# A change to a kernel

A Trainium2 kernel in raw Bass. Each change is traced through the code before it is run; then its result is given, and at the end why.

## The inputs

From the reference program:

~~~python
D_MODEL = 1024
BATCH = 1
SEQ = 512
DEPTH = 2
GRID_W = 64
HEAD_DIM = 64
QBLK = 128
EPS = 1e-6
NEG_INF = -1e30
ROPE_THETA = 10000.0
A_HEADS = 4
A_WIN_R = 8
A_WIN_C = 16
A_COL_BLK = 16
A_KEY_COLS = 32
B_HEADS = 4
B_KV_HEADS = 2
B_WINDOW = 128
T5_BUCKETS = 32
T5_MAX_DIST = 128
C_HEADS = 4
C_KV_HEADS = 2
D_HEADS = 4
D_Q_LORA = 256
D_KV_LORA = 128
D_NOPE = 64
D_ROPE = 32
D_V = 64
N_BRANCH = 4
BRANCH_W = 256
D_FF = ((8 * D_MODEL + 3 * 256 - 1) // (3 * 256)) * 256
A_W = A_HEADS * HEAD_DIM
B_QW = B_HEADS * HEAD_DIM
B_KVW = B_KV_HEADS * HEAD_DIM
C_QW = C_HEADS * HEAD_DIM
C_KVW = C_KV_HEADS * HEAD_DIM
IN_SPLITS = (A_W, A_W, A_W, B_QW, B_KVW, B_KVW, C_QW, C_KVW, C_KVW,
             D_Q_LORA, D_KV_LORA, D_ROPE, N_BRANCH * D_MODEL)
IN_WIDTH = sum(IN_SPLITS)
kernel_name = 'hybrid_gated_encoder_block'
_drawn_inputs = setup_inputs
def setup_inputs(seed: int = 0) -> dict:
    key = jax.random.key(seed)
    ks = jax.random.split(key, 20)
    f32 = jnp.float32
    def nrm(k, shape, scale):
        return jax.random.normal(k, shape, f32) * scale
    def gain(k, shape):
        return 1.0 + 0.05 * jax.random.normal(k, shape, f32)
    return {
        'x': nrm(ks[0], (BATCH, SEQ, D_MODEL), 1.0),
        'w_in': nrm(ks[1], (DEPTH, D_MODEL, IN_WIDTH), D_MODEL ** -0.5),
        'a_rpb': nrm(ks[2], (DEPTH, A_HEADS, 2 * A_WIN_R - 1, 2 * A_WIN_C - 1), 0.5),
        'b_sink': nrm(ks[3], (DEPTH, B_HEADS), 1.0),
        't5_bias': nrm(ks[4], (T5_BUCKETS, B_HEADS), 0.5),
        'c_q_norm': gain(ks[5], (DEPTH, HEAD_DIM)),
        'c_k_norm': gain(ks[6], (DEPTH, HEAD_DIM)),
        'd_q_norm': gain(ks[7], (DEPTH, D_Q_LORA)),
        'd_kv_norm': gain(ks[8], (DEPTH, D_KV_LORA)),
        'd_w_q_up': nrm(ks[9], (DEPTH, D_Q_LORA, D_HEADS * (D_NOPE + D_ROPE)), D_Q_LORA ** -0.5),
        'd_w_kv_up': nrm(ks[10], (DEPTH, D_KV_LORA, D_HEADS * (D_NOPE + D_V)), D_KV_LORA ** -0.5),
        'w_branch': nrm(ks[11], (DEPTH, N_BRANCH, BRANCH_W, D_MODEL), BRANCH_W ** -0.5),
        'w_out': nrm(ks[12], (DEPTH, D_MODEL, D_MODEL), D_MODEL ** -0.5),
        'ln_pre_mix': gain(ks[13], (DEPTH, D_MODEL)),
        'ln_post_mix': gain(ks[14], (DEPTH, D_MODEL)),
        'ln_pre_ffn': gain(ks[15], (DEPTH, D_MODEL)),
        'ln_post_ffn': gain(ks[16], (DEPTH, D_MODEL)),
        'ffn_w_gu': nrm(ks[17], (DEPTH, D_MODEL, 2 * D_FF), D_MODEL ** -0.5),
        'ffn_w_down': nrm(ks[18], (DEPTH, D_FF, D_MODEL), D_FF ** -0.5),
    }
def setup_inputs(seed=0):
    import zlib
    import numpy as np
    out = dict(_drawn_inputs(seed))
    spreads = {}
    factors = {'b_sink': 8.0, 'c_q_norm': 3.47, 'c_k_norm': 3.959, 'd_q_norm': 2.903}
    for name, (base, spread) in spreads.items():
        noise = np.random.default_rng([zlib.crc32(name.encode()), seed]).standard_normal(out[name].shape)
        drawn = base * np.exp(spread * noise) if base else spread * noise
        out[name] = __import__('jax').numpy.asarray(drawn.astype(out[name].dtype))
    for name, factor in factors.items():
        out[name] = (out[name] * factor).astype(out[name].dtype)
    return out
~~~

## The kernel

This version passes the check below. Parts that the changes do not touch are left out, as marked.

~~~python
from contextlib import ExitStack
import numpy as np
import concourse.bass as bass
from concourse import mybir
ALU = mybir.AluOpType
ACT = mybir.ActivationFunctionType
AX = mybir.AxisListType
F32 = mybir.dt.float32
F32R = mybir.dt.float32r
I32 = mybir.dt.int32
P = 128
DM = 1024
KD = DM // P
S = 512
NT = S // P
L = 2
HD = 64
GRID_W, ROWS = 64, 8
# ... lines 19 to 21 left out
NEG = -1e30
QL, KVL, ROPE, DQK = 256, 128, 32, 96
ROPE_THETA = 10000.0
BR = "DABC"
W_IN_AT = dict(Aq=0, Ak=256, Av=512, Bq=768, Bkv=1024, Cq=1280, Ckv=1536, Dlat=1792, gates=2208)
# ... lines 27 to 35 stand in the diff
GU0 = OUT0 + N_OUT
DOWN0 = GU0 + N_GU
PIECES += [(f"out{j}", 2048) for j in range(N_OUT)] + [(f"gu{j}", 2048) for j in range(N_GU)]
PIECES += [(f"down{d}{h}", 1408) for d in range(KD) for h in range(2)]
# ... lines 40 to 48 stand in the diff
WORK = []
for _b in BR:
    WORK += dict(D=["Dlat0", "Dlat1", "Dlat2"] + [f"Dq{t}" for t in range(NT)] + [f"Dkv{t}" for t in range(NT)],
                 A=["Aq0", "Aq1", "Ak0", "Ak1", "Av0", "Av1"], B=["Bq0", "Bq1", "Bk", "Bv"],
                 C=["Cq0", "Cq1", "Ckv0", "Ckv1"])[_b]
    WORK += [("score", _b, h, t) for h in range(4) for t in range(NT)]
WORK_AT = {n: i for i, n in enumerate(WORK)}
N_WORK = len(WORK)
TURN = [("stat", "pre_mix"), ("spread", "pre_mix")]
for _b in BR:
    TURN += dict(D=[("latent", c) for c in range(3)] + [(x, h) for h in range(4) for x in ("Dq", "Dk")],
                 B=["Bv0", "Bv1"], C=[("C", c) for c in range(3)]).get(_b, [])
    TURN += [("prob", _b, h, k) for h in range(4) for k in range(NT)]
for _n in ("post_mix", "pre_ffn", "post_ffn"):
# ... lines 63 to 70 left out
for _b in BR:
    SPLIT += dict(D=[("latent", c) for c in range(3)] + [("V", "D", t) for t in range(NT)]
                  + [(x, h) for h in range(4) for x in ("Dq", "Dk")],
                  A=["Aq0", "Aq1", "Ak0", "Ak1"] + [("V", "A", t) for t in range(NT)],
                  B=["Bq0", "Bq1", "Bk"] + [("V", "B", t) for t in range(NT)],
                  C=[("V", "C", t) for t in range(NT)] + [("C", c) for c in range(3)])[_b]
    for _h in range(4):
        SPLIT += [("prob", _b, _h, k) for k in range(NT)]
        SPLIT += [("o", _b, _h // 2)] if _h % 2 else []
SPLIT += [("merged", d) for d in range(KD)] + [("h", "pre_ffn", d) for d in range(KD)]
ACT0 = len(SPLIT)
SPLIT += [("act", j) for j in range(KF)]
SPLIT_AT = {n: i for i, n in enumerate(SPLIT)}
N_SPLIT = len(SPLIT)
COPY = [f"Dlat{t}" for t in range(NT)] + [f"Dq{t}" for t in range(NT)] + [f"Dk{t}" for t in range(NT)] + ["Cq0", "Cq1", "Ckv0", "Ckv1"]
COPY_AT = {n: i for i, n in enumerate(COPY)}
# ... lines 87 to 110 stand in the diff
    return range(max(0, t - 1), min(NT, t + 2)) if banded(b) else range(NT)
PARAMS = {}
_at = 0
for _n, _w in (("pre_mix", 8), ("post_mix", 8), ("pre_ffn", 8), ("post_ffn", 8), ("latent", 3), ("sink", 4), ("cq", 64), ("ck", 64)):
    PARAMS[_n] = (_at, _at + _w)
    _at += _w
N_PARAM = _at
# ... lines 118 to 129 left out
def at(l, per_layer, n):
    return l * per_layer + n
def view(ap, dims):
    return bass.AP(tensor=ap.tensor, offset=ap.offset, ap=[list(ap.ap[0])] + [list(d) for d in dims])
def program(nc, stream, x_in, const_in, params_in, rpb_in, t5_in, hot_in, out):
# ... lines 135 to 139 left out
    def sb(name, shape, dt, offset):
        size = 4 * int(np.prod(shape[1:]))
        assert base + offset + size <= nc.sbuf_usable_end, (name, base + offset + size)
        return nc.alloc_sbuf_tensor_at(name, shape, dt, offset=base + offset)
    K = 1024
    x = sb("x", [P, KD, S], F32, 0)
    h_hi = sb("h_hi", [P, KD, S], F32R, 16 * K)
    h_lo = sb("h_lo", [P, KD, S], F32R, 32 * K)
    raw = sb("raw", [P, 2, 2048], F32, 48 * K)
# ... lines 149 to 156 stand in the diff
    pt_hi = sb("pt_hi", [P, 2, S], F32R, Z + 48 * K)
    pt_lo = sb("pt_lo", [P, 2, S], F32R, Z + 52 * K)
    yt = sb("yt", [P, 2, S], F32, Z + 52 * K)
    QT, KT = Z + 56 * K, Z + 72 * K
    qa_hi, qa_lo = (sb(f"qa_{n}", [P, 2, S], F32R, QT + o * K) for n, o in (("hi", 0), ("lo", 4)))
    ka_hi, ka_lo = (sb(f"ka_{n}", [P, 2, S], F32R, KT + o * K) for n, o in (("hi", 0), ("lo", 4)))
    qd_hi, qd_lo = (sb(f"qd_{n}", [P, 4, S], F32R, QT + o * K) for n, o in (("hi", 0), ("lo", 8)))
    kd_hi, kd_lo = (sb(f"kd_{n}", [P, 4, S], F32R, KT + o * K) for n, o in (("hi", 0), ("lo", 8)))
# ... lines 165 to 168 left out
    lat_hi = sb("lat_hi", [P, 3, S], F32R, KT)
    lat_lo = sb("lat_lo", [P, 3, S], F32R, KT + 6 * K)
# ... lines 171 to 181 left out
    V = Z + 88 * K
    v_hi = sb("v_hi", [P, NT, 2, 192], F32R, V)
    v_lo = sb("v_lo", [P, NT, 2, 192], F32R, V + 6 * K)
    ffn_t = sb("ffn_t", [P, 2, S], F32, V)
    ffn_g = sb("ffn_g", [P, 2, S], F32, V + 4 * K)
    r_ffn = sb("r_ffn", [P, S], F32, V + 8 * K)
# ... lines 188 to 191 left out
    tiny = sb("tiny", [P, 76], F32, at_params + (4 * N_PARAM + 31) // 32 * 32)
    r_all = sb("r_all", [P, S], F32, at_params + (4 * N_PARAM + 31) // 32 * 32 + 320)
    def scratch(name, offset):
        return dict(sq=sb(f"sq_{name}", [P, 2, S], F32, offset), sum=sb(f"sum_{name}", [P, S], F32, offset + 4 * K))
    norm_z, norm_h = scratch("z", Z + 16 * K), scratch("h", 32 * K)
# ... lines 197 to 203 stand in the diff
        a = PARAMS[name][0] + j
        return params[:, a:a + n]
    ident, mean = c("ident"), c("mean")
    negmax, sums, recip, esink, maxima = (tiny[:, 4 * i:4 * i + 4] for i in range(5))
    r_in, r_out, r_tmp = tiny[:, 0:24], tiny[:, 24:48], tiny[:, 48:72]
# ... lines 209 to 213 left out
    with ExitStack() as ctx:
# ... lines 215 to 218 left out
        main = [psum(f"main{i}") for i in range(2)]
# ... lines 220 to 229 left out
        main_done = sem("main_done")
# ... lines 231 to 241 left out
        tanh_done = sem("tanh_done")
        y_used = sem("y_used")
# ... lines 244 to 253 left out
        gate_scaled = sem("gate_scaled")
# ... lines 255 to 258 left out
        x_pool = sem("x_pool")
# ... lines 260 to 281 left out
        def _(sp):
            sp.dma_start(hot[:, :], hot_in).then_inc(t5_loaded, 16)
            sp.dma_start(t5[:, :], t5_in).then_inc(t5_loaded, 16)
            def load(l, n, slot, size):
                sp.wait_ge(piece_split, l * NP_ + n + 1)
                src = stream[bass.ds(l * NP_ + n, 1), :, 0:size].rearrange("a p c -> (a p) c")
                sp.dma_start(raw[:, slot, 0:size], src).then_inc(piece_in[slot], 16)
# ... lines 289 to 300 left out
            for d in range(0, KD, 2):
                sp.wait_ge(x_dve, at(L, N_X, X0 + min(d + 2, FFN_DVE)))
                if d + 2 > FFN_DVE:
                    sp.wait_ge(x_pool, at(L, KD, d + 2 - FFN_DVE))
# ... lines 305 to 307 left out
        def _(pool):
            pool.sem_inc(piece_split, 2)
            pool.sem_inc(x_pool, X0)
            def split(l, n, slot, size, freed):
                pool.wait_ge(piece_in[slot], l * (8 * NP_) + (n // 2 if isinstance(n, int) else n[1]) * 16 + 16)
                pool.wait_ge(*freed)
                pool.sem_inc(waited, 1)
                pool.tensor_scalar(w_hi[:, slot, 0:size], raw[:, slot, 0:size], 1.0, 0.0, ALU.mult, ALU.add).then_inc(piece_hi, 1)
                m = n if isinstance(n, int) else n[0]
                pool.wait_ge(piece_hi, l * NP_ + m + 1)
                pool.tensor_tensor(w_lo[:, slot, 0:size], raw[:, slot, 0:size], w_hi[:, slot, 0:size].bitcast(F32),
                                   ALU.subtract).then_inc(piece_split, 1)
            ends = dict(Dup=(work_done, "Dkv3"),
                        Aq=(work_done, "Aq1"), Ak=(work_done, "Ak1"), Av=(work_done, "Av1"), Bq=(work_done, "Bq1"),
                        Bkv=(work_done, "Bv"), Cq=(work_done, "Cq1"), Ckv=(work_done, "Ckv1"))
            def free_after(l, n):
                name = PIECES[n][0]
                if name == "Dlat0":
                    return lat_half, at(l, 1, 1)
                if name == "Dlat1":
                    return pv_done, at(l, 9, 1)
                if name in ends:
                    return work_done, at(l, N_WORK, WORK_AT[ends[name][1]] + 1)
# ... lines 331 to 345 stand in the diff
                for n in (DOWN0, DOWN0 + 1):
                    split(l, n, n % 2, KH * P, (main_done, at(l, N_MAIN, (n - OUT0) * 2 + WOUT0 - 2 + 1)))
                with pool.Fori(DOWN0 // 2 + 1, NP_ // 2) as i:
                    split(l, (2 * i, i), 0, KH * P, (down_half, l * KD + i - DOWN0 // 2))
                    split(l, (2 * i + 1, i), 1, KH * P, (main_done, at(l, N_MAIN, DOWNM0 + i - DOWN0 // 2 + 1)))
                for i, d in enumerate(range(FFN_DVE, KD)):
                    pool.wait_ge(scaled, at(l, 2 * KD, KD + i + 1))
                    pool.tensor_tensor(x[:, d, :], x[:, d, :], kept_h[:, d, :], ALU.add).then_inc(x_pool, 1)
        @block.tensor
        def _(pe):
            pe.sem_inc(main_done, 1)
# ... lines 357 to 359 left out
            def three(dst, a_hi, a_lo, b_hi, b_lo, first, last, **kw):
                pe.matmul(dst, a_hi, b_hi, start=first, stop=False, **kw)
                pe.matmul(dst, a_hi, b_lo, start=False, stop=False, **kw)
                return pe.matmul(dst, a_lo, b_hi, start=False, stop=last, **kw)
            def wait_piece(l, n):
                pe.wait_ge(piece_split, at(l, NP_, n + 3))
# ... lines 366 to 379 stand in the diff
                    return
                n = WORK[p]
                if n[0] == "score":
                    q = 16 * BR.index(n[1]) + 4 * n[2] + n[3]
                    pe.wait_ge(max_done if banded(n[1]) else exp_done, at(l, 64, q + 1))
                elif n in FEATURE:
                    pe.wait_ge(feature_done, at(l, len(FEATURE), FEATURE.index(n) + 1))
                elif n[:3] == "Ckv":
                    wait_split(l, ("V", "C", 2 * int(n[3]) + 1))
                elif n in COPY:
                    pe.wait_ge(copied, at(l, N_COPY, COPY_AT[n] + 1))
                elif n[:3] == "Dkv":
                    wait_split(l, ("V", "D", int(n[3])))
                elif n[:2] == "Av":
                    wait_split(l, ("V", "A", 2 * int(n[2]) + 1))
                else:
                    wait_split(l, n)
            def wait_turn(l, t):
# ... lines 398 to 401 left out
                if n[0] == "stat":
                    pe.wait_ge(factor_done, at(l, 4, NORMS.index(n[1]) + 1))
# ... lines 404 to 409 left out
                elif n in ("Bv0", "Bv1"):
                    wait_split(l, ("V", "B", 2 * int(n[2]) + 1))
                else:
                    wait_split(l, n)
            def mean_square(l, name):
# ... lines 415 to 427 left out
                else:
                    pe.wait_ge(summed, at(l, 4 * KD - 2, 2 * KD - 1 if name == "post_mix" else 4 * KD - 2))
                    tile(sc["sum"][:, :], True, False)
                    pe.wait_ge(squared, at(l, 4 * KD, KD * (NORMS.index(name) + 1)))
                    tile(sc["sq"][:, 1, :], False, True).then_inc(turn_done, 1)
            def spread(l, name):
                t = TURN_AT[("spread", name)]
                wait_turn(l, t)
                pe.wait_ge(factor_done, at(l, 4, NORMS.index(name) + 1))
                for tt in range(NT):
# ... lines 438 to 452 stand in the diff
                                   start=(s % STEPS == 0), stop=(s % STEPS == STEPS - 1))
                    if s % STEPS == STEPS - 1:
                        mm.then_inc(main_done, 1)
            def by_feature(l, name, n, col, width):
# ... lines 457 to 463 left out
            def by_token(l, name, n, tiles, col, cols, width):
                w = WORK_AT[name]
                wait_work(l, w)
                for i, t in enumerate(tiles):
                    dst = work[w % 3][:, i * cols:(i + 1) * cols]
# ... lines 469 to 489 left out
            def head(l, b, h):
# ... lines 491 to 499 left out
                def turn_prob(k):
# ... lines 501 to 503 left out
                    pe.wait_ge(prob_done, at(l, 64, 16 * BR.index(b) + 4 * h + qs[-1] + 1))
# ... lines 505 to 531 left out
                gate_steps(l, b, gate_point(b, h, 7))
                values(2)
                values(3)
                gate_steps(l, b, gate_point(b, h, 8))
            def branch_out(l, b):
# ... lines 537 to 543 stand in the diff
                            wait_split(l, ("o", b, k))
                        a = DM * k + P * d
                        mm = three(main[m % 2][:, :], w_hi[:, n % 2, a:a + P], w_lo[:, n % 2, a:a + P],
                                   o_hi[:, k, :], o_lo[:, k, :], k == 0, k == 1)
                    mm.then_inc(main_done, 1)
            with pe.Fori(0, L) as l:
                for t in range(3):
                    wait_work(l, WORK_AT[f"Dlat{t}"])
                for k in range(KD):
                    if k % 4 == 0:
                        wait_piece(l, PIECE[f"Dlat{k // 4}"])
                    wait_split(l, ("h", "pre_mix", k))
                    a, slot = N_LAT * (k % 4), k // 4
# ... lines 557 to 566 left out
                gate_steps(l, "D", 0)
                spread(l, "pre_mix")
                gate_steps(l, "D", 1)
# ... lines 570 to 572 left out
                gate_steps(l, "D", 2)
# ... lines 574 to 590 left out
                gate_steps(l, "D", 3)
# ... lines 592 to 596 left out
                        gate_steps(l, "D", 4 + 2 * h + i)
# ... lines 598 to 601 left out
                for name in ("Aq", "Ak"):
                    wait_piece(l, PIECE[name])
                    for j in range(2):
                        by_feature(l, f"{name}{j}", PIECE[name], P * j, 256)
                wait_piece(l, PIECE["Av"])
# ... lines 607 to 613 left out
                wait_piece(l, PIECE["Bq"])
                for j in range(2):
                    by_feature(l, f"Bq{j}", PIECE["Bq"], P * j, 256)
                wait_piece(l, PIECE["Bkv"])
                by_feature(l, "Bk", PIECE["Bkv"], 0, 256)
                by_feature(l, "Bv", PIECE["Bkv"], P, 256)
                pe.wait_ge(feature_done, at(l, len(FEATURE), FEATURE.index("Bv") + 1))
# ... lines 621 to 627 left out
                wait_piece(l, PIECE["Cq"])
                by_token(l, "Cq0", PIECE["Cq"], (0, 1), 0, 256, 256)
                by_token(l, "Cq1", PIECE["Cq"], (2, 3), 0, 256, 256)
                wait_piece(l, PIECE["Ckv"])
                by_token(l, "Ckv0", PIECE["Ckv"], (0, 1), 0, 256, 256)
                by_token(l, "Ckv1", PIECE["Ckv"], (2, 3), 0, 256, 256)
                gate_steps(l, "C", 0)
                for j in range(3):
                    pe.wait_ge(c_ready, at(l, 2, 1 + j // 2))
                    turn_tiles(l, ("C", j), [c_tm[:, t, P * j:P * j + P] for t in range(NT)])
                    gate_steps(l, "C", 1 + j)
                for h in range(4):
                    if h == 0:
                        wait_split(l, ("C", 2))
                    head(l, "C", h)
                branch_out(l, "C")
                with pe.Fori(0, 2) as i:
                    for s in range(2):
                        pe.wait_ge(piece_split, l * NP_ + 2 * i + (OUT0 + s + 3))
                        for j in range(2):
                            m = 2 * s + j
                            if m < 2:
                                pe.wait_ge(y_used, at(l, 4 * KD, 3 * KD + 6 + m + 1))
                            pe.wait_ge(kept_done, l * 2 * KD + 4 * i + m + 1)
                            for k in range(KD):
                                if m == 0:
                                    wait_split(l, ("merged", k))
# ... lines 655 to 657 left out
                            mm.then_inc(main_done, 1)
                mean_square(l, "post_mix")
                spread(l, "post_mix")
                def gate_up(i, s, js, ks=range(KD), first=False):
                    for j in js if ks[0] == 0 else ():
                        pe.wait_ge(ffn_up if j else ffn_scaled, l * KF + 2 * i + s + 1)
                    for k in ks:
                        if first:
                            wait_split(l, ("h", "pre_ffn", k))
                        for j in js:
# ... lines 668 to 670 left out
                            if k == KD - 1:
                                mm.then_inc(main_done, 1)
# ... lines 673 to 686 left out
                with pe.Fori(0, KD // 2) as i:
                    for d in range(2):
                        pe.wait_ge(ffn_up if d else ffn_scaled, at(l, KF, KF + 2))
                        pe.wait_ge(kept_done, l * 2 * KD + 2 * i + KD + d + 1)
                        for s in range(2):
# ... lines 692 to 698 left out
                            mm.then_inc(main_done if s else down_half, 1)
# ... lines 700 to 702 left out
        def _(act):
            splits = iter(SPLIT)
            def hi(l, name, dst, src, scale=1.0):
                assert next(splits) == name
                act.activation(dst, src, ACT.Copy, scale=scale).then_inc(hi_done, 1)
# ... lines 708 to 712 left out
            def copy(l, name, dst, src):
                assert next(copies) == name
                act.activation(dst, src, ACT.Copy).then_inc(copied, 1)
            def keep(l, name):
                i, sc, kept = NORMS.index(name), scratch_of[name], kept_of[name]
                m0 = WOUT0 if name == "post_mix" else DOWNM0
                for d in range(KD):
                    act.wait_ge(main_done, at(l, N_MAIN, m0 + d + 2))
                    if d >= 2:
                        act.wait_ge(summed, at(l, 4 * KD - 2, (KD if name == "post_mix" else 3 * KD - 1) + d - 1))
                    act.activation(sc["sq"][:, d % 2, :], main[d % 2][:, :], ACT.Square).then_inc(squared, 1)
                    act.activation(kept[:, d, :], main[d % 2][:, :], ACT.Copy, scale=param(name, d)).then_inc(kept_done, 1)
            def mixer_input(l):
                for d in range(KD):
                    act.wait_ge(x_dve, at(l, N_X, X0 + d + 1 if d < FFN_DVE else N_X))
                    if d >= FFN_DVE:
                        act.wait_ge(x_pool, at(l, KD, d - FFN_DVE + 1))
                    hi(l, ("h", "pre_mix", d), h_hi[:, d, :], x[:, d, :], param("pre_mix", d))
                    act.activation(norm_f["sq"][:, d, :], x[:, d, :], ACT.Square).then_inc(squared, 1)
            def ffn_input(l):
                for d in range(KD):
                    if d < MIX_DVE:
                        act.wait_ge(x_dve, at(l, N_X, N_X + d + 1))
                    else:
                        act.wait_ge(x_pool, at(l, KD, X0 + d - MIX_DVE + 1))
# ... lines 738 to 746 stand in the diff
                q0 = 16 * BR.index(b) + 4 * h
                for t in range(NT):
                    w = WORK_AT[("score", b, h, t)]
                    n = P * len(window(b, t))
# ... lines 751 to 753 left out
                    if b == "B":
                        e = act.activation(esink[:, t:t + 1], param("sink", h), ACT.Exp, bias=negmax[:, t:t + 1])
                    e.then_inc(exp_done, 1)
                    for n in gates_after(b, t):
                        gate_tanh(l, b, gate_point(b, h, n))
# ... lines 759 to 764 left out
                if h % 2:
                    act.wait_ge(pv_done, at(l, 9, 1 + 2 * BR.index(b) + h // 2 + 1))
                    dst, src = o_hi[:, h // 2, :], pv[:, :]
                    if b == "B":
                        dst, src = in_blocks(dst), in_sequence(src)
# ... lines 770 to 777 left out
            with act.Fori(0, L) as l:
# ... lines 779 to 792 left out
                for t in range(NT):
                    assert next(copies) == f"Dlat{t}"
                    act.activation(d_tm[:, t, :], banks[t][:, 0:N_LAT], ACT.Copy, scale=r_token[:, t:t + 1]).then_inc(copied, 1)
# ... lines 796 to 802 left out
                gate_tanh(l, "D", 1)
                gate_tanh(l, "D", 2)
# ... lines 805 to 808 left out
                for t in range(NT):
# ... lines 810 to 812 left out
                    value_parts(l, "D", t, view(kv[:, :, HD:P], [[2 * P, 2], [P, 2], [1, HD]]))
                gate_tanh(l, "D", 3)
                for h in range(4):
                    wait_turn_done(l, ("Dq", h))
# ... lines 817 to 822 stand in the diff
                    for j in range(2):
                        n = FEATURE.index(f"{name}{j}")
                        act.wait_ge(feature_done, at(l, len(FEATURE), n + 1))
                        hi(l, f"{name}{j}", dst[:, j, :], feature[:, n, :], scale)
# ... lines 827 to 832 left out
                for j in range(2):
                    wait_work_done(l, f"Av{j}")
                    for i in range(2):
                        src = work[WORK_AT[f"Av{j}"] % 3][:, 256 * i:256 * i + 256].rearrange("p (a c d) -> p a c d", a=2, c=2)
# ... lines 837 to 839 left out
                for j, (name, dst, scale) in enumerate((("Bq0", qa_hi[:, 0, :], HD ** -0.5), ("Bq1", qa_hi[:, 1, :], HD ** -0.5),
                                                        ("Bk", ka_hi[:, 0, :], 1.0))):
                    act.wait_ge(feature_done, at(l, len(FEATURE), FEATURE.index(name) + 1))
# ... lines 843 to 863 left out
                for j in range(3):
                    wait_turn_done(l, ("C", j))
# ... lines 866 to 879 left out
                with act.Fori(0, KF // 2) as i:
                    for s in range(2):
                        act.wait_ge(ffn_scaled, l * KF + 2 * i + s + 3)
                        act.activation(ffn_t[:, s, :], ffn_g[:, s, :], ACT.Tanh, scale=0.5).then_inc(ffn_tanh, 1)
# ... lines 884 to 889 left out
        def _(dve):
# ... lines 891 to 904 left out
            def lo(l, name, dst, src, part, scale=None, after=None):
                assert next(splits) == name
                dve.wait_ge(hi_done, at(l, N_SPLIT, SPLIT_AT[after or name] + 1))
                if scale is None:
                    dve.tensor_tensor(dst, src, part.bitcast(F32), ALU.subtract).then_inc(lo_done, 1)
                else:
                    dve.scalar_tensor_tensor(out=dst, in0=src, scalar=scale, in1=part.bitcast(F32),
                                             op0=ALU.mult, op1=ALU.subtract).then_inc(lo_done, 1)
            def feature_tile(l, name, in_order=False):
                n = FEATURE.index(name)
                dve.wait_ge(work_done, at(l, N_WORK, WORK_AT[name] + 1))
                dst, src, factors = feature[:, n % 4, :], work[WORK_AT[name] % 3][:, :], r_all[:, :]
                if in_order:
# ... lines 918 to 929 stand in the diff
                for i in range(3):
                    step(l, dve.tensor_tensor(t, y, y, ALU.mult))
                    step(l, dve.scalar_tensor_tensor(out=t, in0=t, scalar=-0.5, in1=v, op0=ALU.mult, op1=ALU.mult))
                    e = dve.scalar_tensor_tensor(out=y, in0=t, scalar=1.5, in1=y, op0=ALU.add, op1=ALU.mult)
                    if i == 2 and last is not None:
                        e.then_inc(last, 1)
                    else:
                        step(l, e)
            def sum_squares(l, name, tiles):
                base = dict(pre_mix=0, post_mix=KD, pre_ffn=2 * KD - 1, post_ffn=3 * KD - 1)[name]
                i, sc = NORMS.index(name), scratch_of[name]
                ring = sc["sq"].shape[1]
                for d in range(tiles):
# ... lines 943 to 945 left out
                    else:
                        dve.wait_ge(summed, at(l, 4 * KD - 2, base + d))
                        dve.tensor_tensor(sc["sum"][:, :], sc["sum"][:, :], sc["sq"][:, d % ring, :], ALU.add).then_inc(summed, 1)
# ... lines 949 to 959 left out
            def mixer_input(l):
# ... lines 961 to 964 left out
                dve.tensor_copy(r_all[:, :], factor("pre_mix")).then_inc(mix_factor, 1)
                dve.wait_ge(mix_factor, at(l, 1, 1))
            def output_factor(l, name):
                sum_squares(l, name, KD - 1)
                dve.wait_ge(kept_done, at(l, 2 * KD, KD * (name == "post_ffn") + KD + 2))
                token_factor(l, name)
            def add_output(l, name, d, i, add):
                n, kept = KD * (name == "post_ffn") + i + 1, kept_of[name]
                dve.tensor_tensor(kept[:, d, :], kept[:, d, :], factor(name), ALU.mult).then_inc(scaled, 1)
                if add:
                    dve.wait_ge(scaled, at(l, 2 * KD, n))
                    dve.tensor_tensor(x[:, d, :], x[:, d, :], kept[:, d, :], ALU.add).then_inc(x_dve, 1)
            def wait_work_done(l, name):
                dve.wait_ge(work_done, at(l, N_WORK, WORK_AT[name] + 1))
            def value_parts(l, b, t, src, scale=None):
                last = t if b == "D" else t | 1
                lo(l, ("V", b, t), value_place(v_lo, b, t), src, value_place(v_hi, b, t), scale, after=("V", b, last))
            def norm_and_rotate(l, g0, n, gain):
                x = c_tm[:, :, HD * g0:HD * (g0 + n)]
                heads = x.rearrange("p t (g d) -> p t g d", d=HD)
# ... lines 985 to 1002 left out
            def window_bias(l, h):
                a, blocks = 0, ((1, 2), (0, 3), (0, 2))
                for v, (b0, nb) in enumerate(blocks):
                    src = view(rpb[:, h, 16 * b0:], [[16, nb], [RPB_ROW, ROWS], [1, 16]])
                    mask = view(c("maskA")[:, 48 * v + 16 * b0:], [[16, nb], [0, ROWS], [1, 16]])
                    dst = bias_a[:, h % 2, a:a + nb * P].rearrange("p (b r c) -> p b r c", r=ROWS, c=16)
                    step(l, dve.tensor_tensor(dst, src, mask, ALU.add))
                    a += nb * P
            def head(l, b, h):
                q0, w0 = 16 * BR.index(b) + 4 * h, WORK_AT[("score", b, h, 0)]
                def maximum(t):
# ... lines 1014 to 1029 left out
                    dve.tensor_scalar(negmax[:, t:t + 1], maxima[:, t:t + 1], -1.0, None, ALU.mult).then_inc(max_done, 1)
                def normalise(t):
# ... lines 1032 to 1037 left out
                    dve.tensor_scalar(prob[:, t, 0:n], prob[:, t, 0:n], recip[:, t:t + 1], None, ALU.mult).then_inc(prob_done, 1)
# ... lines 1039 to 1046 left out
                for k in range(NT):
# ... lines 1048 to 1050 left out
                    gate_scale(l, b, gate_point(b, h, 4 + k))
                if h % 2:
                    j = h // 2
                    dst, src, part = o_lo[:, j, :], pv[:, :], o_hi[:, j, :]
                    if b == "B":
                        dst, src, part = in_blocks(dst), in_sequence(src), in_blocks(part)
                    lo(l, ("o", b, j), dst, src, part)
                gate_scale(l, b, gate_point(b, h, 8))
            def gate_outputs(l, b):
# ... lines 1060 to 1072 stand in the diff
                        dve.tensor_tensor(merged[:, d, :], merged[:, d, :], yt[:, d % 2, :], ALU.add).then_inc(merged_done, 1)
                    if b == BR[-1] and d >= KD - 2:
                        merged_lo(d - (KD - 2))
                for d in range(2, KD) if b == BR[-1] else ():
                    merged_lo(d)
            with dve.Fori(0, L) as l:
# ... lines 1079 to 1083 left out
                gate_scale(l, "D", 0)
# ... lines 1085 to 1089 left out
                for i, (lo_c, hi_c) in enumerate(((0, QL), (QL, QL + KVL))):
                    dve.tensor_tensor(d_tm[:, :, lo_c:hi_c], d_tm[:, :, lo_c:hi_c],
                                      view(r_out[:, NT * i:], [[1, NT], [0, hi_c - lo_c]]), ALU.mult).then_inc(latents, 1)
# ... lines 1093 to 1101 left out
                dve.tensor_tensor(k_out[:, :, :, 80:96], wide[2], wide[3], ALU.add).then_inc(latents, 1)
# ... lines 1103 to 1106 left out
                for t in range(NT):
                    kv = work[WORK_AT[f"Dkv{t}"] % 3][:, :].rearrange("p (h c) -> p h c", h=4)
                    value_parts(l, "D", t, view(kv[:, :, HD:P], [[2 * P, 2], [P, 2], [1, HD]]))
# ... lines 1110 to 1114 left out
                for i, (a1, a2) in enumerate(((q1, wcos), (q2, wsin), (q2, wcos), (q1, wsin))):
                    e = dve.tensor_tensor(qr[i], a1, a2, ALU.mult)
                step(l, e)
                dve.tensor_tensor(q1, qr[0], qr[1], ALU.subtract)
                dve.tensor_tensor(q2, qr[2], qr[3], ALU.add).then_inc(latents, 1)
                gate_scale(l, "D", 3)
# ... lines 1121 to 1126 stand in the diff
                for n, (dst, part, scale) in enumerate(((qa_lo[:, 0, :], qa_hi[:, 0, :], HD ** -0.5), (qa_lo[:, 1, :], qa_hi[:, 1, :], HD ** -0.5),
                                                        (ka_lo[:, 0, :], ka_hi[:, 0, :], None), (ka_lo[:, 1, :], ka_hi[:, 1, :], None))):
                    feature_tile(l, FEATURE[n])
                    lo(l, FEATURE[n], dst, feature[:, n, :], part, scale)
                dve.wait_ge(rpb_in_place, 128 * l + 128)
                window_bias(l, 0)
                for t in range(NT):
                    assert next(splits) == ("V", "A", t)
                    dve.wait_ge(hi_done, at(l, N_SPLIT, SPLIT_AT[("V", "A", t | 1)] + 1))
                    for a in range(2):
                        src = work[WORK_AT[f"Av{t // 2}"] % 3][:, 256 * (t % 2) + P * a:256 * (t % 2) + P * a + P]
                        e = dve.scalar_tensor_tensor(out=value_place(v_lo, "A", t)[:, a], in0=src.rearrange("p (c d) -> p c d", d=HD),
                                                     scalar=r_token[:, t:t + 1], in1=value_place(v_hi, "A", t)[:, a].bitcast(F32),
# ... lines 1140 to 1187 left out
                with dve.Fori(0, KF // 2) as i:
                    for s in range(2):
                        n = l * KF + 2 * i + s
                        gate_bank, up_bank = ffn_bank[s]
                        dve.wait_ge(main_done, l * N_MAIN + 4 * i + (GUM0 + 2 * s + 2))
                        dve.wait_ge(lo_done, l * N_SPLIT + 2 * i + (ACT0 + s - 1))
                        dve.tensor_tensor(ffn_g[:, s, :], gate_bank[:, :], r_ffn[:, :], ALU.mult).then_inc(ffn_scaled, 1)
                        dve.wait_ge(ffn_tanh, n + 1)
                        dve.scalar_tensor_tensor(out=ffn_g[:, s, :], in0=ffn_t[:, s, :], scalar=1.0, in1=ffn_g[:, s, :],
                                                 op0=ALU.add, op1=ALU.mult).then_inc(ffn_gate, 1)
                        dve.wait_ge(ffn_gate, n + 1)
                        dve.wait_ge(main_done, l * N_MAIN + 4 * i + (GUM0 + 2 * s + 3))
                        dve.tensor_tensor(ffn_t[:, s, :], up_bank[:, :], r_ffn[:, :], ALU.mult).then_inc(ffn_up, 1)
                        dve.wait_ge(ffn_up, n + 3)
                        dve.scalar_tensor_tensor(out=ffn_g[:, s, :], in0=ffn_g[:, s, :], scalar=0.5, in1=ffn_t[:, s, :],
                                                 op0=ALU.mult, op1=ALU.mult).then_inc(ffn_full, 1)
# ... lines 1204 to 1319 left out
~~~

## The check

Each version is built for the chip and then run in the instruction-level simulator with its race detector on. The run must end, and the outputs must be finite and agree with the reference within bounds. A version can fail by a data race, a semaphore race, a deadlock, NaN or inf, wrong values, a read of memory that it has not written, or a refusal by the build. The simulator fills memory that was never written with NaN and refuses most reads of bytes that still belong to an earlier tile. The race detector takes semaphore waits and drains, with what follows from them, as order. Queue order serves between TensorE's matmuls and transposes, except in the row-tile case below; on another engine it does not order a compute instruction's write after an earlier compute instruction's read, whatever the distance. It also counts as data races, when nothing orders them, two engines on one PSUM bank and 32-partition quadrant, reads included; two matmuls from different row tiles of one tiling mode into one bank and quadrant; and two Pool instructions in which different Q7 cores both read or both write the same 16 partitions, the cores being counted from each operand's start partition. A wait on an engine's compute instruction covers its earlier compute instructions. Most reads of SBUF or PSUM bytes last written under another tensor's name are refused, padding included.

## Change 1, to the kernel above

~~~diff
--- before.py
+++ after.py
@@ -27,9 +27,10 @@
 N_LAT = W_IN_AT["gates"] - W_IN_AT["Dlat"]
 PIECES = []
 for _b in BR:
-    PIECES += dict(D=[("Dlat0", 4 * N_LAT), ("Dlat1", 4 * N_LAT), ("gateD0", 2048), ("Dup", 1280)], A=[("Aq", 2048), ("Ak", 2048), ("Av", 2048)],
-                   B=[("Bq", 2048), ("Bkv", 2048)], C=[("Cq", 2048), ("Ckv", 2048)])[_b]
-    PIECES += [(f"gate{_b}{j}", 2048) for j in range(_b == "D", 4)] + [(f"branch{_b}", 2048)]
+    PIECES += dict(D=[("Dlat0", 4 * N_LAT), ("Dlat1", 4 * N_LAT), ("gateD0", 2048), ("gateD1", 2048), ("Dup", 1280)],
+                   A=[("Aq", 2048), ("Ak", 2048), ("Av", 2048)], B=[("Bq", 2048), ("Bkv", 2048)], C=[("Cq", 2048), ("Ckv", 2048)])[_b]
+    PIECES += [(f"gate{_b}{j}", 2048) for j in dict(D=(2, 3), A=(1, 2, 3)).get(_b, range(4))]
+    PIECES += [("gateA0", 2048)] * (_b == "D") + [(f"branch{_b}", 2048)]
 N_FIRST = len(PIECES)
 N_OUT, N_GU, N_DOWN = 4, KF, 2 * KD
 OUT0 = N_FIRST
@@ -40,9 +41,13 @@
 NP_ = len(PIECES)
 PIECE = {name: n for n, (name, _) in enumerate(PIECES)}
 KH = KF // 2
-GATE0 = {b: 16 * i for i, b in enumerate(BR)}
-Y0 = {b: 16 * i + 8 for i, b in enumerate(BR)}
-WOUT0 = 64
+EARLY = 2
+MAIN = []
+for _b in BR:
+    MAIN += [("gate", _b, j) for j in range(EARLY * (_b == "A"), KD)]
+    MAIN += [("gate", "A", j) for j in range(EARLY * (_b == "D"))] + [("y", _b, j) for j in range(KD)]
+MAIN_AT = {n: i for i, n in enumerate(MAIN)}
+WOUT0 = len(MAIN)
 GUM0 = WOUT0 + KD
 DOWNM0 = GUM0 + 2 * KF
 N_MAIN = DOWNM0 + KD
@@ -87,24 +92,28 @@
 N_COPY = len(COPY)
 FEATURE = ["Aq0", "Aq1", "Ak0", "Ak1", "Bq0", "Bq1", "Bk", "Bv"]
 STEPS = 3 * KD
-GATE_BEFORE = dict(D=[24, 48, 48, 72, 73, 75, 76, 78, 79, 81, 82, 84], A=[0], B=[0], C=[44, 48, 52, 56])
+BRANCH_STEPS = KD * STEPS
+GATE_BEFORE = dict(D=[24, 62, 62, 86, 88, 91, 93, 96, 98, 101, 103, 106], A=[0], B=[0], C=[44, 48, 52, 56])
 def gate_points(b):
-    a_b = (9, 9, 9, 9, 3, 3, 3, 3, 0), (8, 8, 8, 8, 3, 3, 2, 2, 6)
-    heads, last = dict(A=a_b, B=a_b, D=((3, 3, 3, 6, 3, 3, 2, 4, 0), (3, 3, 2, 5, 2, 2, 2, 2, 6)),
+    start = BR.index(b) * BRANCH_STEPS + EARLY * STEPS * (b == "A")
+    end = (BR.index(b) + 1) * BRANCH_STEPS + EARLY * STEPS * (b == "D")
+    heads, last = dict(D=((4, 4, 4, 9, 3, 3, 3, 4, 0), (4, 4, 3, 8, 3, 2, 2, 3, 3)),
+                       A=((7, 7, 7, 7, 2, 2, 2, 2, 0), (6, 6, 6, 6, 2, 2, 1, 1, 6)),
+                       B=((9, 9, 9, 9, 3, 3, 3, 3, 0), (8, 8, 8, 8, 3, 3, 2, 2, 6)),
                        C=((4, 4, 4, 8, 4, 4, 2, 4, 0), (4, 4, 3, 8, 3, 3, 2, 3, 4)))[b]
-    points = list(GATE_BEFORE[b])
+    points = [start + n for n in GATE_BEFORE[b]]
     for n in 3 * heads + last:
         points.append(points[-1] + n)
-    assert points[-1] == 8 * STEPS
-    return points
+    assert points[-1] == end, (b, points[-1], end)
+    return [start] + points
 GATE_POINTS = {b: gate_points(b) for b in BR}
 def gate_point(b, h, n):
     return len(GATE_BEFORE[b]) + 9 * h + n
 def gates_after(b, t):
     return (t,) if banded(b) else range(NT) if t == NT - 1 else ()
 def gate_tiles(b, point):
-    before = GATE_POINTS[b][point - 1] if point else 0
-    return range(before // STEPS, GATE_POINTS[b][point] // STEPS)
+    before, now = GATE_POINTS[b][point:point + 2]
+    return [(BR[i // KD], i % KD) for i in range(before // STEPS, now // STEPS)]
 def banded(b):
     return b in "AB"
 def window(b, t):
@@ -149,8 +158,9 @@
     w_hi = sb("w_hi", [P, 2, 2048], F32R, 64 * K)
     w_lo = sb("w_lo", [P, 2, 2048], F32R, 80 * K)
     Z = 96 * K
-    gates = sb("gates", [P, KD, S], F32, Z)
-    merged = sb("merged", [P, KD, S], F32, Z + 16 * K)
+    gates_d = sb("gates_d", [P, KD, S], F32, Z)
+    gates = sb("gates", [P, KD, S], F32, Z + 16 * K)
+    gates_of, merged = dict(D=gates_d, A=gates, B=gates, C=gates), gates_d
     o_hi = sb("o_hi", [P, 2, S], F32R, Z + 32 * K)
     o_lo = sb("o_lo", [P, 2, S], F32R, Z + 36 * K)
     prob = sb("prob", [P, NT, S], F32, Z + 40 * K)
@@ -197,7 +207,8 @@
     norm_f = dict(sq=sb("sq_f", [P, KD, S], F32, Z + 40 * K), sum=sb("sum_f", [P, S], F32, Z + 56 * K))
     scratch_of = dict(pre_mix=norm_f, post_mix=norm_z, pre_ffn=norm_f, post_ffn=norm_h)
     kept_h = sb("kept_h", [P, KD, S], F32, 16 * K)
-    kept_of = dict(post_mix=gates, post_ffn=kept_h)
+    kept_m = sb("kept_m", [P, KD, S], F32, Z)
+    kept_of = dict(post_mix=kept_m, post_ffn=kept_h)
     def c(name):
         return const[:, CONST[name][0]:CONST[name][1]]
     def param(name, j=0, n=1):
@@ -331,15 +342,15 @@
                 if name.startswith("out"):
                     return main_done, at(l, N_MAIN, WOUT0 + 2 * int(name[3:]) + 2 + 1)
                 if name.startswith("gate"):
-                    return main_done, at(l, N_MAIN, GATE0[name[4]] + 2 * int(name[5]) + 2 + 1)
-                return main_done, at(l, N_MAIN, Y0[name[6]] + KD + 1)
+                    return main_done, at(l, N_MAIN, MAIN_AT[("gate", name[4], 2 * int(name[5]) + 1)] + 2)
+                return main_done, at(l, N_MAIN, MAIN_AT[("y", name[6], KD - 1)] + 2)
             with pool.Fori(0, L) as l:
                 split(l, 0, 0, PIECES[0][1], (main_done, at(l, N_MAIN, 1)))
                 for n in range(1, GU0 + 2):
                     split(l, n, n % 2, PIECES[n][1], free_after(l, n - 2) if n >= 2 else (main_done, at(l, N_MAIN, 1)))
                 for d in range(MIX_DVE, KD):
                     pool.wait_ge(scaled, at(l, 2 * KD, d + 1))
-                    pool.tensor_tensor(x[:, d, :], x[:, d, :], gates[:, d, :], ALU.add).then_inc(x_pool, 1)
+                    pool.tensor_tensor(x[:, d, :], x[:, d, :], kept_m[:, d, :], ALU.add).then_inc(x_pool, 1)
                 with pool.Fori(GU0 // 2 + 1, DOWN0 // 2) as i:
                     for s in range(2):
                         split(l, (2 * i + s, i), s, 2048, (main_done, at(l, N_MAIN, (2 * i + s - OUT0) * 2 + WOUT0 - 2 + 1)))
@@ -366,14 +377,10 @@
             def wait_split(l, name):
                 pe.wait_ge(lo_done, at(l, N_SPLIT, SPLIT_AT[name] + 1))
             def wait_main(l, m):
-                p = m - 2
-                if p < 0:
+                if m < 2:
                     return
-                b, j = p // 16, p % 16
-                if j < KD:
-                    pe.wait_ge(gate_scaled, at(l, 4 * KD, KD * b + j + 1))
-                else:
-                    pe.wait_ge(y_used, at(l, 4 * KD, KD * b + j - KD + 1))
+                kind, b, j = MAIN[m - 2]
+                pe.wait_ge(gate_scaled if kind == "gate" else y_used, at(l, 4 * KD, KD * BR.index(b) + j + 1))
             def wait_work(l, w):
                 p = w - 3
                 if p < 0:
@@ -438,15 +445,15 @@
                     mm = pe.matmul(turn[t % 2][:, P * tt:P * tt + P], view(r_out[:, tt:], [[0, P]]), ident, start=True, stop=True)
                 mm.then_inc(turn_done, 1)
             def gate_steps(l, b, point):
-                before = GATE_POINTS[b][point - 1] if point else 0
-                for s in range(before, GATE_POINTS[b][point]):
-                    j, k, which = s // STEPS, s % STEPS // 3, s % 3
-                    m = GATE0[b] + j
+                for s in range(*GATE_POINTS[b][point:point + 2]):
+                    of, j = BR[s // BRANCH_STEPS], s % BRANCH_STEPS // STEPS
+                    k, which = s % STEPS // 3, s % 3
+                    m = MAIN_AT[("gate", of, j)]
                     if s % STEPS == 0:
                         wait_main(l, m)
                         if j % 2 == 0:
-                            wait_piece(l, PIECE[f"gate{b}{j // 2}"])
-                    slot = PIECE[f"gate{b}{j // 2}"] % 2
+                            wait_piece(l, PIECE[f"gate{of}{j // 2}"])
+                    slot = PIECE[f"gate{of}{j // 2}"] % 2
                     col = 256 * k + P * (j % 2)
                     w = (w_lo if which == 2 else w_hi)[:, slot, col:col + P]
                     mm = pe.matmul(main[m % 2][:, :], w, (h_lo if which == 1 else h_hi)[:, k, :],
@@ -537,7 +544,7 @@
                 n = PIECE[f"branch{b}"]
                 wait_piece(l, n)
                 for d in range(KD):
-                    m = Y0[b] + d
+                    m = MAIN_AT[("y", b, d)]
                     wait_main(l, m)
                     for k in range(2):
                         if d == 0:
@@ -738,9 +745,9 @@
                     hi(l, ("h", "pre_ffn", d), h_hi[:, d, :], x[:, d, :], param("pre_ffn", d))
                     act.activation(norm_f["sq"][:, d, :], x[:, d, :], ACT.Square).then_inc(squared, 1)
             def gate_tanh(l, b, point):
-                for j in gate_tiles(b, point):
-                    act.wait_ge(gate_scaled, at(l, 4 * KD, KD * BR.index(b) + j + 1))
-                    act.activation(gates[:, j, :], gates[:, j, :], ACT.Tanh, scale=0.5).then_inc(tanh_done, 1)
+                for of, j in gate_tiles(b, point):
+                    act.wait_ge(gate_scaled, at(l, 4 * KD, KD * BR.index(of) + j + 1))
+                    act.activation(gates_of[of][:, j, :], gates_of[of][:, j, :], ACT.Tanh, scale=0.5).then_inc(tanh_done, 1)
             def value_parts(l, b, t, src, scale=1.0):
                 hi(l, ("V", b, t), value_place(v_hi, b, t), src, scale)
             def head(l, b, h):
@@ -817,6 +824,8 @@
                     hi(l, ("Dq", h), qd_hi[0:DQK, h, :], turn[TURN_AT[("Dq", h)] % 2][0:DQK, :], DQK ** -0.5)
                     wait_turn_done(l, ("Dk", h))
                     hi(l, ("Dk", h), kd_hi[0:DQK, h, :], turn[TURN_AT[("Dk", h)] % 2][0:DQK, :])
+                for n in range(4, 12):
+                    gate_tanh(l, "D", n)
                 for h in range(4):
                     head(l, "D", h)
                 for name, dst, scale in (("Aq", qa_hi, HD ** -0.5), ("Ak", ka_hi, 1.0)):
@@ -918,12 +927,12 @@
                     dst, src, factors = in_sequence(dst), in_blocks(src), in_blocks(factors)
                 dve.tensor_tensor(dst, src, factors, ALU.mult).then_inc(feature_done, 1)
             def gate_scale(l, b, point):
-                for j in gate_tiles(b, point):
-                    if j == 0 and b != BR[0]:
-                        dve.wait_ge(y_used, at(l, 4 * KD, KD * BR.index(b)))
-                    m = GATE0[b] + j
+                for of, j in gate_tiles(b, point):
+                    if j == 0 and of in BR[2:]:
+                        dve.wait_ge(y_used, at(l, 4 * KD, KD * BR.index(of)))
+                    m = MAIN_AT[("gate", of, j)]
                     dve.wait_ge(main_done, at(l, N_MAIN, m + 2))
-                    dve.tensor_tensor(gates[:, j, :], main[m % 2][:, :], r_all[:, :], ALU.mult).then_inc(gate_scaled, 1)
+                    dve.tensor_tensor(gates_of[of][:, j, :], main[m % 2][:, :], r_all[:, :], ALU.mult).then_inc(gate_scaled, 1)
             def root(l, n, last=None):
                 v, y, t = r_in[:, 0:n], r_out[:, 0:n], r_tmp[:, 0:n]
                 step(l, dve.tensor_scalar(y.bitcast(I32), v.bitcast(I32), -0.5, float(0x5F3759DF), ALU.mult, ALU.add))
@@ -1060,13 +1069,13 @@
                 def merged_lo(d):
                     lo(l, ("merged", d), h_lo[:, d, :], merged[:, d, :], h_hi[:, d, :], 0.5)
                 for d in range(KD):
-                    m = Y0[b] + d
+                    m = MAIN_AT[("y", b, d)]
                     dve.wait_ge(main_done, at(l, N_MAIN, m + 2))
                     dve.wait_ge(tanh_done, at(l, 4 * KD, KD * BR.index(b) + d + 1))
                     dst = merged[:, d, :] if b == BR[0] else yt[:, d % 2, :]
                     if b != BR[0] and d >= 2:
                         dve.wait_ge(merged_done, at(l, 3 * KD, KD * (BR.index(b) - 1) + d - 1))
-                    dve.scalar_tensor_tensor(out=dst, in0=gates[:, d, :], scalar=1.0, in1=main[m % 2][:, :],
+                    dve.scalar_tensor_tensor(out=dst, in0=gates_of[b][:, d, :], scalar=1.0, in1=main[m % 2][:, :],
                                              op0=ALU.add, op1=ALU.mult).then_inc(y_used, 1)
                     if b != BR[0]:
                         dve.wait_ge(y_used, at(l, 4 * KD, KD * BR.index(b) + d + 1))
@@ -1121,6 +1130,8 @@
                 for h in range(4):
                     lo(l, ("Dq", h), qd_lo[0:DQK, h, :], turn[TURN_AT[("Dq", h)] % 2][0:DQK, :], qd_hi[0:DQK, h, :], DQK ** -0.5)
                     lo(l, ("Dk", h), kd_lo[0:DQK, h, :], turn[TURN_AT[("Dk", h)] % 2][0:DQK, :], kd_hi[0:DQK, h, :])
+                for n in range(4, 12):
+                    gate_scale(l, "D", n)
                 for h in range(4):
                     head(l, "D", h)
                 gate_outputs(l, "D")
~~~

### Trace

1. Diff, hunk by hunk. PIECES moves `gateD1` ahead of `Dup` and `gateA0` ahead of `branchD`. GATE0/Y0 give way to the list MAIN with EARLY = 2. GATE_BEFORE and the point tables change to global steps with a leading start. Memory: `gates_d` at Z, `gates` at Z+16K, and `merged` becomes `gates_d`; `kept_m` is at Z. `free_after`, `gate_steps`, `branch_out`, `gate_scale` and `gate_outputs` take indices from MAIN_AT, `wait_main` reads MAIN, and `gate_tanh` takes its tiles from `gate_tiles`. ACT and DVE each gain a loop over points 4 to 11 of D. Pool's x add reads `kept_m`.

2. Piece numbers. D: Dlat0 0, Dlat1 1, gateD0 2, gateD1 3, Dup 4, gateD2 5, gateD3 6, gateA0 7, branchD 8. A: Aq 9, Ak 10, Av 11, gateA1 to gateA3 12 to 14, branchA 15. B runs 16 to 22 and C 23 to 29. N_FIRST is 30 as before, so OUT0 and all later parities hold. `("gateA0", 2048)` appears once. The stream packing is in left-out lines and is not judged.

3. MAIN. D gates 0–7, A gates 0,1 at 8,9, y D 10–17, A gates 2–7 at 18–23, y A 24–31, B gates 32–39, y B 40–47, C gates 48–55, y C 56–63. The length is 64, so WOUT0 is unchanged. PE must issue in this order for the count `main_done` = m+2 to hold: A0 and A1 come out of D's points, then `branch_out(l, "D")`, then A2. That agrees.

4. Do the points add up? D: 106 + 3×34 = 208, plus 4+4+3+8+3+2+2+3+3 = 32, gives 240 = 192+48. A: 240 + 3×36 + 36 = 384. B: 384 + 3×48 + 48 = 576. C: 576 + 56 + 102 + 34 = 768. The builder's assert holds for all four, and point p now spans entries p and p+1.

5. Slot frees. gateD1 (3) waits Dlat1's `pv_done`. Dup (4) waits gate D 1, `main_done` 3. gateD2 (5) waits gate D 3, value 5. gateD3 (6) waits Dkv3. gateA0 (7) waits gate D 5, value 7. branchD (8) waits gate D 7, value 9. Aq (9) waits gate A 1, 9+2 = 11. Ak (10) waits y D 7, 17+2 = 19. Every slot's last reader is named.

6. Can Pool's order and PE's order lock? Point 1 is steps 24..62: tile 1 ends at 48 and tile 2 starts there, needing piece 3, whose condition lies in the earlier latent matmuls. Dup needs only tile 1, issued before PE uses Dup. Point 7 (93..96) ends tile 3, and point 8 starts tile 4 with piece 5, which needs just tile 3. Piece 6 needs Dkv3, issued before point 3. Step 192 (head 2, n=3, 186..195) starts A0 with piece 7, needing tile 5, which ended at step 144. No cycle here.

7. New dependence: tile 2 in point 1 runs `wait_main` for m=2, MAIN[0] = gate D 0, `gate_scaled` 1. DVE gives it in `gate_scale(l, "D", 0)`, after `mixer_input`, which needs the spread. PE issues `spread(l, "pre_mix")` before `gate_steps(l, "D", 1)`. Lines 1079 to 1083 are left out; nothing printed makes them need PE work after point 1. Tile 3 begins at step 72 in point 3 and needs gate D 1, scaled by point 1 on DVE; that call is in left-out lines, but tile 1 still belongs to point 1 as before.

8. The added loops. Point 7 is the only one of 4 to 11 that ends a tile (tile 3). DVE does it after all Dq/Dk `lo`; ACT's tanh follows all its `hi`. The `lo` instructions wait `hi_done`, which precede ACT's tanh, so ACT waits DVE and DVE waits only `main_done` 5. PE reaches point 7 with tile 1 scaled, and tile 4 at point 8 needs tile 2, scaled by `gate_scale(l, "D", 3)` before the `lo`s. Tile 5 starts at step 120 in head 0 n=3 and needs tile 3: DVE has it before its heads.

9. D heads. Points after 106: 110,114,118,127,130,133,136,140,140; 144,148,152,161,164,167,170,174,174; 178,182,186,195,...,208; 212,216,219,227,230,232,234,237,240. Tile 6 starts at 144 (head 1 n=1), needing tile 4 (head 0 n=3). Tile 7 starts at 168 (head 1 n=6), needing tile 5 (head 1 n=0). That gap is within a head, but `gates_after` puts points 0 to 3 at the last score on ACT, and DVE's printed `gate_scale(l, b, gate_point(b, h, 4 + k))` loop is for the later points. C has the same shape: its tile 5 starts at 120 in n=7, needing tile 3 from n=1. A1 starts at 216, needing gate D 7 from head 2 n=3. A1 ends at n=8, where DVE scales after `lo` of o, the place where D's tile 7 ended before.

10. A heads: A2 starts in head 0 n=0, m=18, MAIN[16] = y D 6, `y_used` 7; A3 needs y D 7. Later ends are 264, 288, 312, 336, 360, 384, each start needing a tile two back, already at an earlier point. y D 0 (m=10) waits `gate_scaled` 9 and y D 1 waits 10, matching A0 and A1. The tanh counts follow the same order, so `tanh_done` 8+d+1 names A d.

11. In-place hazard: y D writes `merged[:, d, :]` with `in0=gates_d[:, d, :]`, the identical view, elementwise, with the other input in PSUM. It is legal, and tanh is awaited first. `merged` and `gates_d` are one tensor, so the name rule is met.

12. Does A0 in `gates` overwrite live bytes? y D reads `gates_d`, not `gates`, so dropping the `y_used` wait for A is sound. B and C still wait 16 and 24 at j = 0. In layer 1 the previous use of Z+16K is `act_hi`, read by PE in layer 0's down matmuls, which DVE's wait on `main_done` before it scales A0 covers. Some D temporaries have left-out offsets; if any lie at Z+16K, they feed the Dq/Dk turns, which DVE's `lo` has waited through before a head begins.

13. `kept_m` over `merged` at Z: ACT's `keep` waits `main_done` WOUT0+2, and PE issued that after `wait_split(l, ("merged", k))` for all k, so DVE's `lo` and ACT's `hi` reads are done. ACT's Square into `sq_z` at Z+16K covers C's `gates`: the DVE reads precede those `lo`s. DVE's own `sum` write at Z+20K over `gates[:, 2, :]` is ordered by the chain DVE, PE, ACT `squared`, DVE; queue order is not needed. Readers of `kept_m` (DVE, Pool) take bytes written by ACT, or by DVE's scaling in place, under that name, and `gates_d` in layer 1 is written before it is read.

14. PSUM: `main[m % 2]` is rewritten only after MAIN[m-2] is drained; the Trainium skill's PSUM page makes two engines on one bank and quadrant a collision, and `wait_main` prevents it. The out tiles wait `y_used` 3·KD+7 and +8, the y C 6 and 7 tiles at m = 62, 63.

15. Weighing: no fault is found. The riskiest access is the early write of A0 into `gates` at Z+16K; the `gates_of` split closes it against y D, and `if j == 0 and of in BR[2:]` guards later branches. The residue is in left-out lines (stream packing, D temporaries). The forecast is a pass.

Verdict before the run: it passes the check (chance of passing: 85 in 100).

### Result

The version passed the check.

## Why change 1 passed

A near version deadlocked:

~~~text
DeadlockException: Deadlock detected!
simulate(): machine quiescent with 13 timeline(s) still parked — deadlock:
  Core 0: DVE waits for ACT, ACT waits for DVE.
  The program has branches, so an instruction said to be still to come may never run.
  Core 0: DVE is stuck at I-6311 (TensorTensor, kernel.py:916): hi_done (Sem115) is 23 and must be >= 24. ACT I-4757 (Activation, kernel.py:714) adds 1 on each pass of its loop, and ACT is stuck in that loop at I-4951; 134 more instructions would add to it.
[cut]
~~~

From that version to this one:

~~~diff
--- before.py
+++ after.py
@@ -825,4 +825,6 @@
                     wait_turn_done(l, ("Dk", h))
                     hi(l, ("Dk", h), kd_hi[0:DQK, h, :], turn[TURN_AT[("Dk", h)] % 2][0:DQK, :])
+                for n in range(4, 12):
+                    gate_tanh(l, "D", n)
                 for h in range(4):
                     head(l, "D", h)
@@ -1129,4 +1131,6 @@
                     lo(l, ("Dq", h), qd_lo[0:DQK, h, :], turn[TURN_AT[("Dq", h)] % 2][0:DQK, :], qd_hi[0:DQK, h, :], DQK ** -0.5)
                     lo(l, ("Dk", h), kd_lo[0:DQK, h, :], turn[TURN_AT[("Dk", h)] % 2][0:DQK, :], kd_hi[0:DQK, h, :])
+                for n in range(4, 12):
+                    gate_scale(l, "D", n)
                 for h in range(4):
                     head(l, "D", h)
~~~

The weak place is the count on `gate_scaled`. D's `GATE_BEFORE` now ends at 106, and point 7 runs steps 93 to 96, so tile 3 ends there, outside the heads. In the kernel before change 1 points 4 to 11 ran only from 72 to 84 and ended no tile, so neither ACT nor DVE needed a call. The two `for n in range(4, 12)` loops supply the missing scale and tanh.

The near version lacks both loops. Tile 3 is skipped, so the next `gate_scale`, for tile 4 in head 0 (which ends at 120, inside 118 to 127), would raise the semaphore only to 4. ACT's `gate_tanh` for tile 4 waits for `KD * BR.index(of) + j + 1`, which is 5.

The message fits. Eight `h`, three latent, four V and eight Dq/Dk splits make `hi_done` 23, and DVE waits for 24, D's first `prob`. ACT, which must give it, is stuck at I-4951. The excerpt does not say what that instruction waits for; likely it is this tanh.

The rule comes from the code: the semaphore counts tiles in order, so every point that ends a tile needs a call on both engines. With the loops, DVE's scale of tile 3 waits only for `main_done` 5, and ACT's tanh follows that scale, each before its own engine enters a head.

On a chip. No chip run of this version is shown, and a pass in the simulator leaves that open.

The trace in hindsight. The forecast was right. Step 8 decided it: point 7 ends tile 3, DVE scales it after the Dq/Dk `lo`, and tile 5 needs it at step 120. The step did not say that without the loops `gate_scaled` would stay one below the value for which ACT's tanh waits, and step 15 called the early A0 write the riskiest access.

Step 1 is false in "GATE_BEFORE and the point tables change to global steps": `GATE_BEFORE` stays relative, and `start + n` makes the points global.

The sums in steps 2 to 5, 9 and 10 recount correctly. Steps 6, 7 and 12 rested partly on left-out lines: the latent matmuls, the place of Dkv3, DVE's call for point 1 and the D temporaries. The pass settles those doubts for the simulator.

To carry over. When a table of work points is shifted so that a tile ends at a point that used to end none, check that every engine that counts those tiles makes its call for that point, in the same order.
